# Stick-breaking attention scores: high/low operand split for the wider query blocks, with new staging buffers and slot table

A Trainium2 kernel in raw Bass, reviewed for correctness before it was run.

## The reference

~~~python
import math
import jax, jax.numpy as jnp
from jax import lax
import numpy as np
D_MODEL = 1024
BATCH = 1
SEQ = 512
DEPTH = 1
CHUNK = 64
D_MIX = D_MODEL
D_SSM = D_MIX // 2
D_ATT = D_MIX - D_SSM
SSM_GROUP = 16
N_SSM_GROUPS = D_SSM // SSM_GROUP
SSM_STATE = 64
HEAD_DIM = 64
N_HEADS = D_ATT // HEAD_DIM
LEFT_CHUNKS = 8
BAND = (LEFT_CHUNKS + 1) * CHUNK
MAX_REL = 128
D_FF = -(-8 * D_MODEL // (3 * 256)) * 256
D_IN = D_SSM + 3 * D_ATT
EPS = 1e-6
DT_MIN = 1e-3
DT_MAX = 1e-1
def rmsnorm(x, g):
    xf = x.astype(jnp.float32)
    y = xf * lax.rsqrt(jnp.mean(xf * xf, axis=-1, keepdims=True) + EPS)
    return (y * g.astype(jnp.float32)).astype(x.dtype)
def s5_mixer(u, lam_re, lam_im, log_dt, b_re, b_im, c_re, c_im, d_skip, w_glu, b_glu):
    bsz, seq, _ = u.shape
    f32 = jnp.float32
    uf = u.astype(f32).reshape(bsz, seq, N_SSM_GROUPS, SSM_GROUP)
    lam = lax.complex(lam_re.astype(f32), lam_im.astype(f32))
    dt = jnp.exp(log_dt.astype(f32))[:, None]
    lam_bar = jnp.exp(lam * dt)
    b_mat = lax.complex(b_re.astype(f32), b_im.astype(f32))
    b_bar = ((lam_bar - 1.0) / lam)[..., None] * b_mat
    bu = jnp.einsum('bsgh,gph->bsgp', uf.astype(jnp.complex64), b_bar)
    a = jnp.broadcast_to(lam_bar, bu.shape)
    def combine(left, right):
        a_l, b_l = left
        a_r, b_r = right
        return a_r * a_l, a_r * b_l + b_r
    _, states = lax.associative_scan(combine, (a, bu), axis=1)
    c_mat = lax.complex(c_re.astype(f32), c_im.astype(f32))
    y = jnp.einsum('bsgp,ghp->bsgh', states, c_mat).real + d_skip.astype(f32) * uf
    y = jax.nn.gelu(y.reshape(bsz, seq, D_SSM))
    y = y * jax.nn.sigmoid(y @ w_glu.astype(f32) + b_glu.astype(f32))
    return y.astype(u.dtype)
def chunked_attention(q, k, v, rel_bias):
    bsz, seq, _ = q.shape
    n_chunks = seq // CHUNK
    shp = (bsz, n_chunks, CHUNK, N_HEADS, HEAD_DIM)
    qc, kc, vc = q.reshape(shp), k.reshape(shp), v.reshape(shp)
    pad = ((0, 0), (LEFT_CHUNKS, 0), (0, 0), (0, 0), (0, 0))
    kp, vp = jnp.pad(kc, pad), jnp.pad(vc, pad)
    kb = jnp.concatenate([kp[:, j:j + n_chunks] for j in range(LEFT_CHUNKS + 1)], axis=2)
    vb = jnp.concatenate([vp[:, j:j + n_chunks] for j in range(LEFT_CHUNKS + 1)], axis=2)
    key_chunk = jnp.arange(n_chunks)[:, None] - LEFT_CHUNKS + (jnp.arange(BAND) // CHUNK)[None, :]
    valid = key_chunk >= 0
    rel = jnp.arange(BAND)[None, :] - LEFT_CHUNKS * CHUNK - jnp.arange(CHUNK)[:, None]
    idx = jnp.clip(rel, -MAX_REL, MAX_REL) + MAX_REL
    bias = rel_bias.astype(jnp.float32)[:, idx]
    scores = jnp.einsum('bnqhd,bnkhd->bhnqk', qc, kb).astype(jnp.float32) / math.sqrt(HEAD_DIM)
    scores = scores + bias[None, :, None, :, :]
    scores = jnp.where(valid[None, None, :, None, :], scores, -1e30)
    probs = jax.nn.softmax(scores, axis=-1)
    out = jnp.einsum('bhnqk,bnkhd->bnqhd', probs.astype(v.dtype), vb)
    return out.reshape(bsz, seq, D_ATT)
def first_inputs(seed: int = 0) -> dict:
    key = jax.random.key(seed)
    ks = jax.random.split(key, 24)
    f32 = jnp.float32
    L, G, P, H = DEPTH, N_SSM_GROUPS, SSM_STATE, SSM_GROUP
    def nrm(k, shape, scale):
        return jax.random.normal(k, shape, f32) * scale
    def gain(k, n):
        return 1.0 + 0.05 * jax.random.normal(k, (L, n), f32)
    lam_re = -0.5 + 0.01 * jax.random.normal(ks[3], (L, G, P), f32)
    lam_im = math.pi * jnp.arange(P, dtype=f32)[None, None, :] + 0.01 * jax.random.normal(ks[4], (L, G, P), f32)
    log_dt = jax.random.uniform(ks[5], (L, G), f32, math.log(DT_MIN), math.log(DT_MAX))
    return {
        "x": jax.random.normal(ks[0], (BATCH, SEQ, D_MODEL), f32),
        "norm_mix_g": gain(ks[1], D_MODEL),
        "w_in": nrm(ks[2], (L, D_MODEL, D_IN), D_MODEL ** -0.5),
        "ssm_lam_re": lam_re,
        "ssm_lam_im": lam_im,
        "ssm_log_dt": log_dt,
        "ssm_b_re": nrm(ks[6], (L, G, P, H), (2.0 * H) ** -0.5),
        "ssm_b_im": nrm(ks[7], (L, G, P, H), (2.0 * H) ** -0.5),
        "ssm_c_re": nrm(ks[8], (L, G, H, P), (2.0 * P) ** -0.5),
        "ssm_c_im": nrm(ks[9], (L, G, H, P), (2.0 * P) ** -0.5),
        "ssm_d": nrm(ks[10], (L, G, H), 1.0),
        "ssm_w_glu": nrm(ks[11], (L, D_SSM, D_SSM), D_SSM ** -0.5),
        "ssm_b_glu": nrm(ks[12], (L, D_SSM), 0.02),
        "attn_rel_bias": nrm(ks[13], (L, N_HEADS, 2 * MAX_REL + 1), 0.5),
        "norm_ssm_out_g": gain(ks[14], D_SSM),
        "norm_att_out_g": gain(ks[15], D_ATT),
        "w_out": nrm(ks[16], (L, D_MIX, D_MODEL), D_MIX ** -0.5),
        "norm_ffn_g": gain(ks[17], D_MODEL),
        "w_gate": nrm(ks[18], (L, D_MODEL, D_FF), D_MODEL ** -0.5),
        "w_up": nrm(ks[19], (L, D_MODEL, D_FF), D_MODEL ** -0.5),
        "w_down": nrm(ks[20], (L, D_FF, D_MODEL), D_FF ** -0.5),
        "norm_final_g": 1.0 + 0.05 * jax.random.normal(ks[21], (D_MODEL,), f32),
    }
def first_block(x, norm_mix_g, w_in, ssm_lam_re, ssm_lam_im, ssm_log_dt, ssm_b_re, ssm_b_im,
              ssm_c_re, ssm_c_im, ssm_d, ssm_w_glu, ssm_b_glu, attn_rel_bias,
              norm_ssm_out_g, norm_att_out_g, w_out, norm_ffn_g, w_gate, w_up, w_down,
              norm_final_g):
    for l in range(DEPTH):
        h = rmsnorm(x, norm_mix_g[l])
        proj = h @ w_in[l]
        u_ssm = proj[..., :D_SSM]
        q = proj[..., D_SSM:D_SSM + D_ATT]
        k = proj[..., D_SSM + D_ATT:D_SSM + 2 * D_ATT]
        v = proj[..., D_SSM + 2 * D_ATT:]
        y_ssm = s5_mixer(u_ssm, ssm_lam_re[l], ssm_lam_im[l], ssm_log_dt[l], ssm_b_re[l], ssm_b_im[l],
                         ssm_c_re[l], ssm_c_im[l], ssm_d[l], ssm_w_glu[l], ssm_b_glu[l])
        y_att = chunked_attention(q, k, v, attn_rel_bias[l])
        mixed = jnp.concatenate([rmsnorm(y_ssm, norm_ssm_out_g[l]),
                                 rmsnorm(y_att, norm_att_out_g[l])], axis=-1)
        x = x + mixed @ w_out[l]
        h2 = rmsnorm(x, norm_ffn_g[l])
        x = x + (jax.nn.silu(h2 @ w_gate[l]) * (h2 @ w_up[l])) @ w_down[l]
    return rmsnorm(x, norm_final_g)
DEPTH_2 = 4
N_MIXERS = 3
SB_HEAD_DIM = 128
SB_HEADS = D_MODEL // SB_HEAD_DIM
DIFF_HALF_DIM = 128
DIFF_HEADS = D_MODEL // (2 * DIFF_HALF_DIM)
MEM_HEAD_DIM = 64
MEM_HEADS = 4
MEM_LEN = 256
MEM_WIDTH = MEM_HEADS * MEM_HEAD_DIM
MIX_WIDTH = D_MODEL
IN_WIDTH = 3 * MIX_WIDTH + MEM_WIDTH
OUT_IN_WIDTH = MIX_WIDTH + MEM_WIDTH
CONV_WIDTH = 3
D_FF_2 = -(-8 * D_MODEL // (3 * 256)) * 256
BLOCK_Q = 128
N_DIFF = (DEPTH_2 + 1) // 3
N_CONV = DEPTH_2 // 3
NORM_EPS = 1e-6
HEAD_NORM_EPS = 1e-5
LAMBDA_STD = 0.1
def _rmsnorm(x, g, eps=NORM_EPS):
    xf = x.astype(jnp.float32)
    y = xf * lax.rsqrt(jnp.mean(xf * xf, axis=-1, keepdims=True) + eps)
    return (y * g.astype(jnp.float32)).astype(x.dtype)
def _heads(t, n_heads, d):
    b, s, _ = t.shape
    return t.reshape(b, s, n_heads, d).transpose(0, 2, 1, 3)
def _rev_cumsum(u):
    shp = u.shape
    nc = shp[-1] // BLOCK_Q
    uc = u.reshape(shp[:-1] + (nc, BLOCK_Q))
    r = jnp.arange(BLOCK_Q)
    tri = (r[:, None] >= r[None, :]).astype(u.dtype)
    within = jnp.einsum('...cj,js->...cs', uc, tri, precision=lax.Precision.HIGHEST)
    c = jnp.arange(nc)
    later = (c[:, None] > c[None, :]).astype(u.dtype)
    suffix = jnp.einsum('...k,kc->...c', within[..., 0], later,
                        precision=lax.Precision.HIGHEST)
    return (within + suffix[..., None]).reshape(shp)
def _stick_breaking(cols):
    b, seq, _ = cols.shape
    q = _heads(cols[..., :MIX_WIDTH], SB_HEADS, SB_HEAD_DIM) * (SB_HEAD_DIM ** -0.5)
    k = _heads(cols[..., MIX_WIDTH:2 * MIX_WIDTH], SB_HEADS, SB_HEAD_DIM)
    v = _heads(cols[..., 2 * MIX_WIDTH:], SB_HEADS, SB_HEAD_DIM)
    outs = []
    for i in range(seq // BLOCK_Q):
        end = (i + 1) * BLOCK_Q
        qb = q[:, :, i * BLOCK_Q:end]
        z = jnp.einsum('bhqd,bhkd->bhqk', qb, k[:, :, :end]).astype(jnp.float32)
        qpos = i * BLOCK_Q + jnp.arange(BLOCK_Q)
        mask = jnp.arange(end)[None, :] < qpos[:, None]
        u = jnp.where(mask, jax.nn.softplus(z), 0.0)
        a = jnp.where(mask, jnp.exp(z - _rev_cumsum(u)), 0.0)
        outs.append(jnp.einsum('bhqk,bhkd->bhqd', a.astype(v.dtype), v[:, :, :end]))
    o = jnp.concatenate(outs, axis=2)
    return o.transpose(0, 2, 1, 3).reshape(b, seq, MIX_WIDTH)
def _diff_attention(cols, lam_q1, lam_k1, lam_q2, lam_k2, g_head, layer_idx):
    b, seq, _ = cols.shape
    scale = DIFF_HALF_DIM ** -0.5
    qh = cols[..., :MIX_WIDTH].reshape(b, seq, DIFF_HEADS, 2, DIFF_HALF_DIM) * scale
    kh = cols[..., MIX_WIDTH:2 * MIX_WIDTH].reshape(b, seq, DIFF_HEADS, 2, DIFF_HALF_DIM)
    q1 = qh[..., 0, :].transpose(0, 2, 1, 3)
    q2 = qh[..., 1, :].transpose(0, 2, 1, 3)
    k1 = kh[..., 0, :].transpose(0, 2, 1, 3)
    k2 = kh[..., 1, :].transpose(0, 2, 1, 3)
    v = _heads(cols[..., 2 * MIX_WIDTH:], DIFF_HEADS, 2 * DIFF_HALF_DIM)
    lambda_init = 0.8 - 0.6 * math.exp(-0.3 * layer_idx)
    f32 = jnp.float32
    lam = (jnp.exp(jnp.sum(lam_q1.astype(f32) * lam_k1.astype(f32)))
           - jnp.exp(jnp.sum(lam_q2.astype(f32) * lam_k2.astype(f32))) + lambda_init)
    slopes = 2.0 ** (-8.0 * jnp.arange(1, DIFF_HEADS + 1, dtype=f32) / DIFF_HEADS)
    outs = []
    for i in range(seq // BLOCK_Q):
        end = (i + 1) * BLOCK_Q
        qpos = i * BLOCK_Q + jnp.arange(BLOCK_Q)
        dist = (qpos[:, None] - jnp.arange(end)[None, :]).astype(f32)
        mask = dist >= 0.0
        bias = -slopes[:, None, None] * dist
        def probs(qq, kk):
            s = jnp.einsum('bhqd,bhkd->bhqk', qq[:, :, i * BLOCK_Q:end],
                           kk[:, :, :end]).astype(f32) + bias
            return jax.nn.softmax(jnp.where(mask, s, -jnp.inf), axis=-1)
        a = probs(q1, k1) - lam * probs(q2, k2)
        outs.append(jnp.einsum('bhqk,bhkd->bhqd', a.astype(v.dtype), v[:, :, :end]))
    o = jnp.concatenate(outs, axis=2).transpose(0, 2, 1, 3)
    o = _rmsnorm(o, g_head, HEAD_NORM_EPS) * (1.0 - lambda_init)
    return o.reshape(b, seq, MIX_WIDTH)
def _short_conv(cols, conv_w):
    gate_b = cols[..., :MIX_WIDTH]
    gate_c = cols[..., MIX_WIDTH:2 * MIX_WIDTH]
    h = cols[..., 2 * MIX_WIDTH:]
    u = gate_c * h
    y = lax.conv_general_dilated(
        u, conv_w[:, None, :].astype(u.dtype),
        window_strides=(1,), padding=[(CONV_WIDTH - 1, 0)],
        dimension_numbers=('NWC', 'WIO', 'NWC'),
        feature_group_count=MIX_WIDTH)
    return gate_b * y
def _memory_attention(mq, mem_n, w_kv):
    b, seq, _ = mq.shape
    kv = mem_n @ w_kv
    km = kv[..., :MEM_WIDTH].reshape(b, MEM_LEN, MEM_HEADS, MEM_HEAD_DIM)
    vm = kv[..., MEM_WIDTH:].reshape(b, MEM_LEN, MEM_HEADS, MEM_HEAD_DIM)
    q = mq.reshape(b, seq, MEM_HEADS, MEM_HEAD_DIM)
    s = jnp.einsum('bshd,bmhd->bhsm', q, km).astype(jnp.float32) * MEM_HEAD_DIM ** -0.5
    p = jax.nn.softmax(s, axis=-1)
    o = jnp.einsum('bhsm,bmhd->bshd', p.astype(vm.dtype), vm)
    return o.reshape(b, seq, MEM_WIDTH)
def _swiglu(x, w_in, w_out):
    gu = x @ w_in
    return (jax.nn.silu(gu[..., :D_FF_2]) * gu[..., D_FF_2:]) @ w_out
def second_inputs(seed: int = 0) -> dict:
    key = jax.random.key(seed)
    ks = jax.random.split(key, 17)
    f32 = jnp.float32
    n = lambda k, shape, s: jax.random.normal(k, shape, f32) * s
    return {
        "x": n(ks[0], (BATCH, SEQ, D_MODEL), 1.0),
        "mem": n(ks[1], (BATCH, MEM_LEN, D_MODEL), 1.0),
        "g_mix": 1.0 + n(ks[2], (DEPTH_2, D_MODEL), 0.02),
        "w_in": n(ks[3], (DEPTH_2, D_MODEL, IN_WIDTH), D_MODEL ** -0.5),
        "w_mem_kv": n(ks[4], (DEPTH_2, D_MODEL, 2 * MEM_WIDTH), D_MODEL ** -0.5),
        "w_o": n(ks[5], (DEPTH_2, OUT_IN_WIDTH, D_MODEL), OUT_IN_WIDTH ** -0.5),
        "g_ffn": 1.0 + n(ks[6], (DEPTH_2, D_MODEL), 0.02),
        "w_ffn_in": n(ks[7], (DEPTH_2, D_MODEL, 2 * D_FF_2), D_MODEL ** -0.5),
        "w_ffn_out": n(ks[8], (DEPTH_2, D_FF_2, D_MODEL), D_FF_2 ** -0.5),
        "lam_q1": n(ks[9], (N_DIFF, DIFF_HALF_DIM), LAMBDA_STD),
        "lam_k1": n(ks[10], (N_DIFF, DIFF_HALF_DIM), LAMBDA_STD),
        "lam_q2": n(ks[11], (N_DIFF, DIFF_HALF_DIM), LAMBDA_STD),
        "lam_k2": n(ks[12], (N_DIFF, DIFF_HALF_DIM), LAMBDA_STD),
        "g_diff_head": 1.0 + n(ks[13], (N_DIFF, 2 * DIFF_HALF_DIM), 0.02),
        "conv_w": n(ks[14], (N_CONV, CONV_WIDTH, D_MODEL), CONV_WIDTH ** -0.5),
        "g_mem": 1.0 + n(ks[15], (D_MODEL,), 0.02),
        "g_final": 1.0 + n(ks[16], (D_MODEL,), 0.02),
    }
def second_block(x, mem, g_mix, w_in, w_mem_kv, w_o, g_ffn, w_ffn_in, w_ffn_out,
              lam_q1, lam_k1, lam_q2, lam_k2, g_diff_head, conv_w, g_mem, g_final):
    mem_n = _rmsnorm(mem, g_mem)
    for i in range(DEPTH_2):
        kind = i % N_MIXERS
        j = i // N_MIXERS
        hn = _rmsnorm(x, g_mix[i])
        proj = hn @ w_in[i]
        cols, mq = proj[..., :3 * MIX_WIDTH], proj[..., 3 * MIX_WIDTH:]
        if kind == 0:
            mix = _stick_breaking(cols)
        elif kind == 1:
            mix = _diff_attention(cols, lam_q1[j], lam_k1[j], lam_q2[j], lam_k2[j],
                                  g_diff_head[j], i)
        else:
            mix = _short_conv(cols, conv_w[j])
        mo = _memory_attention(mq, mem_n, w_mem_kv[i])
        x = x + jnp.concatenate([mix, mo], axis=-1) @ w_o[i]
        x = x + _swiglu(_rmsnorm(x, g_ffn[i]), w_ffn_in[i], w_ffn_out[i])
    return _rmsnorm(x, g_final)
def setup_inputs(seed=0):
    out = dict(first_inputs(seed))
    for name, value in second_inputs(seed + 1).items():
        if name != "x":
            out[name + "_2"] = value
    return out
def reference(
    x, norm_mix_g, w_in, ssm_lam_re, ssm_lam_im, ssm_log_dt, ssm_b_re, ssm_b_im, ssm_c_re,
    ssm_c_im, ssm_d, ssm_w_glu, ssm_b_glu, attn_rel_bias, norm_ssm_out_g, norm_att_out_g, w_out,
    norm_ffn_g, w_gate, w_up, w_down, norm_final_g, mem_2, g_mix_2, w_in_2, w_mem_kv_2, w_o_2,
    g_ffn_2, w_ffn_in_2, w_ffn_out_2, lam_q1_2, lam_k1_2, lam_q2_2, lam_k2_2, g_diff_head_2,
    conv_w_2, g_mem_2, g_final_2,
):
    x = first_block(
        x, norm_mix_g, w_in, ssm_lam_re, ssm_lam_im, ssm_log_dt, ssm_b_re, ssm_b_im, ssm_c_re,
        ssm_c_im, ssm_d, ssm_w_glu, ssm_b_glu, attn_rel_bias, norm_ssm_out_g, norm_att_out_g,
        w_out, norm_ffn_g, w_gate, w_up, w_down, norm_final_g,
    )
    return second_block(
        x, mem_2, g_mix_2, w_in_2, w_mem_kv_2, w_o_2, g_ffn_2, w_ffn_in_2, w_ffn_out_2,
        lam_q1_2, lam_k1_2, lam_q2_2, lam_k2_2, g_diff_head_2, conv_w_2, g_mem_2, g_final_2,
    )
_drawn_inputs = setup_inputs
def setup_inputs(seed=0):
    import zlib
    import numpy as np
    out = dict(_drawn_inputs(seed))
    spreads = {}
    factors = {'ssm_lam_re': 8.0,
     'ssm_b_glu': 6.737,
     'lam_k1_2': 8.0,
     'g_diff_head_2': 4.678,
     'g_mem_2': 8.0,
     'g_final_2': 2.741}
    for name, (base, spread) in spreads.items():
        noise = np.random.default_rng([zlib.crc32(name.encode()), seed]).standard_normal(out[name].shape)
        drawn = base * np.exp(spread * noise) if base else spread * noise
        out[name] = __import__('jax').numpy.asarray(drawn.astype(out[name].dtype))
    for name, factor in factors.items():
        out[name] = (out[name] * factor).astype(out[name].dtype)
    return out
~~~

## The kernel before

This version passed the check below.

Parts that the change does not touch are left out, as marked.

~~~python
import math
from contextlib import ExitStack
import concourse.bass as bass
from concourse import mybir
F32 = mybir.dt.float32
F32R = mybir.dt.float32r
ALU = mybir.AluOpType
ACT = mybir.ActivationFunctionType
AX = mybir.AxisListType
P = 128
T = 512
TT = T // P
D = 1024
KD = D // P
FF = 2816
KF = FF // P
DS = 512
GRP, HG, NS = 32, 16, 64
ST = GRP * NS // P
NH1, DH1 = 8, 64
MAXREL = 128
NL = 4
NH2, DH2 = 8, 128
MEM, MH, MD = 256, 4, 64
WIN2 = 3 * D + MH * MD
KO = (D + MH * MD) // P
BANK = 512
UNIT = 2048
NEG, BIG = -1e30, 3e38
EPS, HEPS = 1e-6, 1e-5
U_IN1, U_GLU, U_OUT1 = 0, 8, 9
U_GU1 = U_OUT1 + 4
U_DN1 = U_GU1 + 2 * (FF // 256)
U_KV = U_DN1 + 12
U_L0 = U_KV + 2 * NL
L_V, L_O, L_GU, L_DN = 9, 13, 21, 43
PER_LAYER = 55
UNITS = U_L0 + NL * PER_LAYER
ZK = {0: 0, 1: 512, 3: 896, 2: 1024}
ZQ = {0: 0, 2: 128, 3: 512, 1: 1024}
ZW = 1280
def wk(j):
    return T - P * j
def wq(i):
    return P * (i + 1)
C_MIX1, C_FFN1, C_FIN1, C_MIX2, C_FFN2, C_MEM, C_FIN2 = 0, 8, 16, 24, 56, 88, 96
C_SSM, C_ATT, C_BGLU, C_D, C_DIFF, C_LAM, C_END = 104, 108, 112, 116, 120, 122, 126
C_CONV = 126
def width(u):
    if not isinstance(u, int):
        return UNIT
    if U_DN1 <= u < U_KV:
        return 2 * 512 if (u - U_DN1) % 6 == 5 else UNIT
    o = (u - U_L0) % PER_LAYER
    if u < U_L0:
        return UNIT
    if L_O <= o < L_GU:
        return 5 * 256
    return 2 * 512 if o >= L_DN and (o - L_DN) % 6 == 5 else UNIT
MZ, MTR, MPV = ([f + 2 * h for h in range(4)] for f in (8, 11, 12))
KZ = [20, 24, 28, 32, 36, 40, 47, 52]
KTURN = [23, 27, 31, 35, 39, 43, 51, 55]
KPV = [25, 29, 33, 37, 41, 45, 53, 56]
DZ = [20, 28, 36, 48]
def at_slot(table, s, after=0):
    return [h for h, n in enumerate(table) if n is not None and n + after == s]
def has_h(r):
    return r not in (2, 11)
def h_index(r):
    return sum(has_h(q) for q in range(r))
def gain_col(r):
    if r == 0:
        return C_MIX1
    if r == 1:
        return C_FFN1
    if r % 2:
        return C_MIX2 + KD * ((r - 3) // 2)
    return C_FFN2 + KD * ((r - 4) // 2)
def loop(eng, n, body, peel=1):
    for i in range(peel):
        body(i)
    if n > peel:
        with eng.Fori(peel, n) as i:
            body(i)
def build(nc, A, out, ext_dram):
    with ExitStack() as ctx:
        sems = {}
        def S(name):
            if name not in sems:
                sems[name] = ctx.enter_context(nc.semaphore(name))
            return sems[name]
        top = [1152]
        def at(name, offset, shape, dt=F32):
# ... lines 94 to 145 left out
        skew = nc.dram_tensor("bias_skew", (NH1, P, 640), F32, kind="Internal").ap()
        assert top[0] <= 229344, top[0]
        NC = T // 4
# ... lines 149 to 190 left out
        ps = ctx.enter_context(nc.psum_tensor("ps", [P, 8 * BANK], F32))
# ... lines 192 to 220 left out
        def evictions(l):
            return L_O if l == 2 else 2 + 2 * (L_O - 2)
        def g_in(l):
            return G_L0 + sum(evictions(m) + 22 for m in range(l))
        def g_gu(l):
            return g_in(l) + evictions(l)
        def evicted(n, half):
            return n + 1 if n < 2 else 2 + 2 * (n - 2) + half + 1
        def sub_index(l, n):
# ... lines 230 to 236 left out
        def out_bank(l, t):
            return (4, 5, 0, 1, 6, 7, 2, 3)[t] if l == 1 else (4 + t) % 8
        def mix_index(l, slot):
            order = (0, 1, 8, 2, 3, 9, 4, 5, 6, 7) if l == 2 else (8, 9, 0, 1, 2, 3, 4, 5, 6, 7)
            return 8 + 10 * l + order.index(slot)
        prep = at("prep", place(20 * ST * 4), [P, 20, ST])
        pw_re = at("pw_re", A0 + 61440, [P, ST, 5])
        pw_neg = at("pw_neg", A0 + 61760, [P, ST, 5])
        pc_re = at("pc_re", A0 + 62080, [P, ST, 4])
        pc_im = at("pc_im", A0 + 62336, [P, ST, 4])
        rho4 = at("rho4", place(ST * 4), [P, ST])
        dcol = at("dcol", place(ST * 4), [P, ST])
        mask32 = at("mask32", place(32 * 4), [P, 32])
        assert top[0] <= 229344, top[0]
        pbuf = [at(f"pbuf{i}", H0 + 5120 * i, [P, ZW]) for i in range(2)]
        ptb = [at(f"ptb{i}", H0 + 10240 + 6144 * i, [P, ZW]) for i in range(2)]
        bsb = [rstd, sqacc]
        hacc = at("hacc", GS0, [P, T])
        hrst = at("hrst", GS0 + 2048, [P, T])
        yg = at("yg", H0 + 24576, [P, 4, T])
        gh = at("gh", A0, [P, 4, T], F32R)
        gl = at("gl", A0 + 8192, [P, 4, T], F32R)
        sig = at("sig", H0 + 16384, [P, 4, T])
        qp = [at(f"qp{i}", QKV2 + 12288 * i, [P, 2, T]) for i in range(2)]
        kp = [at(f"kp{i}", QKV2 + 12288 * i + 4096, [P, 2, T]) for i in range(2)]
        vp = [at(f"vp{i}", QKV2 + 12288 * i + 8192, [P, TT, 256]) for i in range(2)]
        TMP = QKV2 + 24576
        rest = at("rest", TMP, [P, ZW + 8])
        stick = at("stick", TMP + 5152, [P, ZW])
        sticks_t = at("sticks_t", TMP + 10272, [P, ZW])
        dp = [at(f"dp{i}", TMP + 5120 * i, [P, ZW]) for i in range(2)]
        dpt = at("dpt", TMP + 10240, [P, ZW])
        osq = [at(f"osq{i}", TMP + 15360 + 2048 * i, [P, T]) for i in range(2)]
        ors = at("ors", TMP + 19456, [P, T])
        dbias = at("dbias", TMP + 21504, [P, T])
        dneg = at("dneg", SQB0, [P, T])
        dist = at("dist", SQB0 + 2048, [P, T])
        mp = [at(f"mp{i}", A0 + (4 + 2 * i) * 2 * T * 4, [P, 4, MEM]) for i in range(2)]
        mt = at("mt", A0 + 5 * 2 * T * 4, [P, 2, T])
        cv = at("cv", SQB0, [P, T + 2])
        cy = [at(f"cy{i}", US0 + 2048 * i, [P, T]) for i in range(2)]
        def bc(ap2, n):
            m = ap2.shape[1]
            return ap2.rearrange("p (a m) -> p a m", a=1).broadcast_to([P, n, m])
        def bcl(ap2, n):
            m = ap2.shape[1]
            return ap2.rearrange("p (m a) -> p m a", a=1).broadcast_to([P, m, n])
        n_small = [0]
        LAMBDA_INIT = 0.8 - 0.6 * math.exp(-0.3)
        block = ctx.enter_context(nc.Block())
        @block.sync
        def _(sp):
            x_rows = A["x"][0].rearrange("(t p) d -> p t d", p=P)
            sp.dma_start(rows_a[C_MIX1:C_MIX1 + 8, :], A["norm_mix_g"][0].rearrange("(t p) -> t p", p=P)).then_inc(S("x_part0"), 16)
            sp.dma_start(xtok[:, :, 0:256], x_rows[:, :, 0:256]).then_inc(S("x_part0"), 16)
            for k, name in ((0, "ssm_lam_re"), (1, "ssm_lam_im")):
                sp.dma_start(rows_s[0:ST, k, :], A[name][0].rearrange("(i g) s -> i (g s)", g=2)).then_inc(S("ssm_loaded"), 16)
            sp.dma_start(ldt[0:ST, :], A["ssm_log_dt"][0].rearrange("(i g) -> i g", g=2)).then_inc(S("ssm_loaded"), 16)
            sp.dma_start(xtok[:, :, 256:512], x_rows[:, :, 256:512]).then_inc(S("x_part1"), 16)
            def load(slot, kn, cn, src, need):
                dst = raw[:, slot, 0:kn * cn].rearrange("p (k n) -> p k n", n=cn)
                if need is not None:
                    sp.wait_ge(lo_made, need)
                sp.dma_start(dst, src).then_inc(loaded[slot], 16)
            def pair_loop(n, u0, kn, cn, src_of, peel=0, per=2):
                def turn(i):
# ... lines 303 to 321 left out
            for half in range(2):
                dst = raw[:, 0, UNIT // 2 * half:UNIT // 2 * half + UNIT // 2].rearrange("p (k n) -> p k n", n=256)
                sp.dma_start(dst, w_in1[:, 4 * half:4 * half + 4, 0:256]).then_inc(loaded[0] if half else S("half_loaded"), 16)
            sp.dma_start(xtok[:, :, 512:1024], x_rows[:, :, 512:1024]).then_inc(S("x_part2"), 16)
            load(1, KD, 256, w_in1[:, :, 256:512], None)
            def small(dst, src):
                n_small[0] += 1
                sp.dma_start(dst, src).then_inc(S("small_loaded"), 16)
            def vec(c, name, n, w=None):
                v = A[name] if w is None else w
# ... lines 332 to 360 left out
            rows = bass.AP(tensor=ext_dram.tensor, offset=0, ap=[[640, NH1], [0, P], [1, 639]])
            sp.dma_start(skew[:, :, 0:639], rows).then_inc(S("skewed"), 16)
            for u in range(5, 8):
                in_unit(u)
            sp.wait_ge(S("skewed"), 16)
            def bias(h):
                if h >= 2:
                    sp.wait_ge(S("a1_s"), 4 * (h - 1))
                else:
                    sp.wait_ge(acc_free, 6)
                    sp.wait_ge(S("const_r"), 2)
                near = bass.AP(tensor=skew.tensor, offset=640 * P * h + 127, ap=[[639, P], [1, 448]])
# ... lines 373 to 414 left out
        def _(pool):
# ... lines 416 to 424 left out
            g.affine_select(out=ident[:, :], in_=ident[:, :], compare_op=ALU.not_equal, fill=1.0,
                            base=0, pattern=[[-1, P]], channel_multiplier=1).then_inc(const_ready, 1)
            g.affine_select(out=mask[:, :], in_=mask[:, :], compare_op=ALU.is_gt, fill=0.0,
                            base=0, pattern=[[-1, P]], channel_multiplier=1).then_inc(const_ready, 1)
            g.affine_select(out=upper[:, :], in_=upper[:, :], compare_op=ALU.is_gt, fill=1.0,
                            base=0, pattern=[[-1, P]], channel_multiplier=1).then_inc(const_ready, 1)
# ... lines 431 to 443 left out
            RND = 1.5 * 2.0 ** 23
# ... lines 445 to 542 left out
        def _(act):
# ... lines 544 to 682 left out
            def gelu(c):
# ... lines 684 to 686 left out
                act.wait_ge(S("ssm_y"), 4)
                a.activation(gh[:, c, :], yg[:, c, :], ACT.Copy).then_inc(S("gelu_hi"), 1)
            def tap_rows(half):
                act.wait_ge(S("k_added"), half + 1)
                taps = bank(4, 2 * BANK).rearrange("p (i n) -> p i n", i=8)
                for q in range(4):
                    rows = slice(32 * (3 - q), 32 * (3 - q) + 32)
                    a.activation(tm[rows, 8 * half:8 * half + 8, 32 * q:P], taps[rows, :, 0:P - 32 * q], ACT.Copy).then_inc(S("t_rows"), 1)
            def probs_out(h):
                act.wait_ge(S("a1_tr"), h + 1)
                if h >= 2:
                    act.wait_ge(S("a1_pv"), h // 2)
                a.activation(ptb[h % 2][:, :], bank(3, ZW), ACT.Copy).then_inc(S("a1_pt"), 1)
            def att_square(c):
                act.wait_ge(S("ssm_t"), 14 * 4)
# ... lines 702 to 708 left out
            def tokens_out(n):
# ... lines 710 to 712 left out
                src = bank(6).rearrange("p (i t r) -> p t i r", i=4, t=4)
                a.activation(ytok[:, :, :].rearrange("p t (i r) -> p t i r", i=4), src, ACT.Copy).then_inc(S("ytok_ready"), 1)
            def features_out(n):
                act.wait_ge(S("ssm_ytr"), n + 1)
                a.activation(yg[:, n, :], bank(6 if n else 7), ACT.Copy).then_inc(S("yg_ready"), 1)
            def exponentials(t):
                for i in range(4):
# ... lines 720 to 723 left out
            def scaled(t):
                act.wait_ge(S("a1_rec"), t + 1)
                for i in range(4):
                    z = pbuf[t % 2][:, ZQ[i]:ZQ[i] + wq(i)]
                    a.activation(z, z, ACT.Copy, scale=rec[:, t % 2, i:i + 1]).then_inc(S("a1_p"), 1)
            for t in range(NH1):
                exponentials(t)
# ... lines 731 to 761 left out
            for c in range(4):
                act.wait_ge(S("hn_y"), c + 1)
                a.activation(act2[:, 4 + c, 0, :], ya[:, c, :], ACT.Copy).then_inc(mix_hi, 1)
            for c in range(4):
                if c < 3:
# ... lines 767 to 777 left out
            for c in range(4):
                act.wait_ge(S("hn_y"), 4 + c + 1)
                a.activation(act2[:, c, 0, :].rearrange("p (c t) -> p t c", t=4), yg[:, c, :].rearrange("p (t c) -> p t c", t=4),
                             ACT.Copy).then_inc(mix_hi, 1)
            ahead(U_OUT1)
            ahead(U_OUT1 + 1)
# ... lines 784 to 796 left out
            def kv_out(n):
                act.wait_ge(unit_used, U_KV + n + 1)
                b = kv_bank(n) * BANK
                src = ps[:, b:b + 2 * BANK].rearrange("p (a n) -> p a n", a=2)[:, :, 0:MEM]
                a.activation((km, vm)[n % 2][:, n // 2, :, :], src, ACT.Copy).then_inc(S("kv_taken"), 1)
            ahead(U_KV)
            kv_out(0)
# ... lines 804 to 815 left out
                    act.wait_ge(S("m_tr"), m - 1)
                for i in range(4):
                    a.activation(mp[h % 2][:, i, :], src[:, MEM * i:MEM * (i + 1)], ACT.Exp, bias=ngm[:, h % 2, i:i + 1],
                                 scale=MD ** -0.5, accum_out=sums[:, h % 2, i:i + 1]).then_inc(S("m_exp"), 1)
            def memory_turned(l, h, b):
                m = MH * l + h
                act.wait_ge(S("m_tr"), m + 1)
                if m:
                    act.wait_ge(S("m_pv"), m)
                a.activation(mt[:, :, :], ps[:, b * BANK:(b + 2) * BANK].rearrange("p (a n) -> p a n", a=2),
                             ACT.Copy).then_inc(S("m_pt"), 1)
            def memory_high(l, f):
                act.wait_ge(S("m_pv"), MH * l + 2 * f + 2)
                a.activation(act2[:, 8 + f, 0, :], bank(memory_bank(l, f)), ACT.Copy).then_inc(mix_hi, 1)
            def memory_step(n):
                if n in (6, 10):
                    memory_high(2, (n - 6) // 4)
                if n % 2 == 0 and 2 <= n <= 8:
                    memory_exp(2, (n - 2) // 2, bank(4, 2 * BANK))
                if n % 2 and 3 <= n <= 9:
                    memory_turned(2, (n - 3) // 2, 4)
            def memory_slot(l, s):
                for h in at_slot(MZ, s):
                    memory_exp(l, h, bank(6, 2 * BANK))
                for h in at_slot(MTR, s):
                    memory_turned(l, h, 0)
                for h in at_slot(MPV, s, 1):
                    if h % 2:
                        memory_high(l, h // 2)
            def stick_slot(idx, s):
                for h in at_slot(KZ, s):
                    act.wait_ge(S("k_z"), NH2 * idx + h + 1)
                    a.activation(rest[:, 0:ZW], ps[:, 0:ZW], ACT.Sigmoid, scale=-1.0).then_inc(S("k_rest"), 1)
                    a.activation(stick[:, :], ps[:, 0:ZW], ACT.Sigmoid).then_inc(S("k_stick"), 1)
                for h in at_slot(KPV, s, 1):
                    act.wait_ge(S("k_o"), NH2 * idx + h + 1)
                    a.activation(act2[:, h, 0, :], bank(3), ACT.Copy).then_inc(mix_hi, 1)
                for h in at_slot(KTURN, s):
                    n = NH2 * idx + h
                    act.wait_ge(S("k_tr"), n + 1)
                    if n:
                        act.wait_ge(S("k_o"), n)
                    a.activation(sticks_t[:, :], ps[:, 0:ZW], ACT.Copy).then_inc(S("k_at"), 1)
            def differential_slot(s):
                if s == DZ[0]:
                    act.wait_ge(S("d_lamsum"), 1)
                    a.activation(lam[:, 2:4], bank(3, 2), ACT.Exp).then_inc(S("d_lamexp"), 1)
                for c in range(2):
                    for hd in at_slot(DZ, s, 1 + c):
                        act.wait_ge(S("d_ngm"), 2 * hd + c + 1)
                        for i in range(4):
                            z = dp[c][:, ZQ[i]:ZQ[i] + wq(i)]
                            a.activation(z, z, ACT.Exp, bias=ngm[:, c, i:i + 1],
                                         accum_out=sums[:, c, i:i + 1]).then_inc(S("d_exp"), 1)
                for hd in at_slot(DZ, s, 5):
                    act.wait_ge(S("d_tr"), hd + 1)
                    if hd:
                        act.wait_ge(S("d_pv"), hd)
                    a.activation(dpt[:, :], ps[:, 0:ZW], ACT.Copy).then_inc(S("d_pt"), 1)
                for hd in at_slot(DZ, s, 6):
                    act.wait_ge(S("d_pv"), hd + 1)
# ... lines 877 to 883 left out
                for hd in at_slot(DZ, s, 8):
                    for d in range(2):
                        act.wait_ge(S("d_on"), 2 * hd + d + 1)
                        a.activation(act2[:, 2 * hd + d, 0, :], us[:, d, :], ACT.Copy).then_inc(mix_hi, 1)
            def slot_step(l, s):
                memory_slot(l, s)
# ... lines 890 to 893 left out
            def conv_step(n):
                if n in (4, 7, 10, 13):
                    for t in (2 * ((n - 4) // 3), 2 * ((n - 4) // 3) + 1):
                        act.wait_ge(S("c_y"), t + 1)
                        a.activation(act2[:, t, 0, :], cy[t % 2][:, :], ACT.Copy).then_inc(mix_hi, 1)
            for l in range(NL):
                u0 = u_layer(l)
# ... lines 901 to 932 left out
            for t in range(3):
                a.activation(otok[:, t, 512:1024], bank(4 + t), ACT.Copy, scale=rstdc[:, t:t + 1]).then_inc(S("out_second"), 1)
        @block.vector
        def _(dve):
# ... lines 937 to 942 left out
            def low(u, i=0, per=0):
# ... lines 944 to 951 left out
                v.tensor_tensor(wlo[:, u % 2, 0:n], raw[:, u % 2, 0:n], whi[:, u % 2, 0:n].bitcast(F32),
                                ALU.subtract).then_inc(lo_made, 1)
            def lows(first, last):
                for u in range(first, last):
                    low(u)
            def residual(r, wait, src, mode, before={}, after={}, flush=(), amid={}):
                def finish(t):
                    if has_h(r):
                        hn = KD * h_index(r) + t
                        dve.wait_ge(h_hi, hn + 1)
                        v.scalar_tensor_tensor(out=hl[:, t, :], in0=x[:, t, :], scalar=col(gain_col(r) + t),
                                               in1=hh[:, t, :].bitcast(F32), op0=ALU.mult,
                                               op1=ALU.subtract).then_inc(h_ready, 1)
                def add_square(t):
                    n = squares(r, t)
# ... lines 967 to 1288 left out
            def att_low(c):
                dve.wait_ge(mix_hi, c + 1)
                v.tensor_tensor(act2[:, 4 + c, 1, :], ya[:, c, :], act2[:, 4 + c, 0, :].bitcast(F32), ALU.subtract).then_inc(mix_ready, 1)
            def gelu_low(c):
                dve.wait_ge(S("gelu_hi"), c + 1)
                v.tensor_tensor(gl[:, c, :], yg[:, c, :], gh[:, c, :].bitcast(F32), ALU.subtract).then_inc(S("gelu_lo"), 1)
            half_sum(0, 0)
            dve.wait_ge(S("ssm_y"), 4)
# ... lines 1297 to 1321 left out
            for c in range(4):
                dve.wait_ge(mix_hi, 4 + c + 1)
                hi, lo = (act2[:, c, k, :].rearrange("p (c t) -> p t c", t=4) for k in range(2))
                v.tensor_tensor(lo, yg[:, c, :].rearrange("p (t c) -> p t c", t=4), hi.bitcast(F32), ALU.subtract).then_inc(mix_ready, 1)
            lows(U_OUT1 + 2, U_OUT1 + 4)
            def out1_ready(t):
# ... lines 1328 to 1339 left out
            def memory_low_halves(ks):
                for k in ks:
                    dve.wait_ge(S("mem_hi"), k + 1)
                    v.scalar_tensor_tensor(out=ml[:, k, :], in0=bank(k % 4, MEM), scalar=col(C_MEM + k),
                                           in1=mh[:, k, :].bitcast(F32), op0=ALU.mult, op1=ALU.subtract).then_inc(S("mem_ready"), 1)
            def second_half():
                lows(U_DN1 + 8, U_DN1 + 11)
# ... lines 1347 to 1357 left out
            def mix_low(slot, src, n):
                dve.wait_ge(mix_hi, n + 1)
                v.tensor_tensor(act2[:, slot, 1, :], src, act2[:, slot, 0, :].bitcast(F32), ALU.subtract).then_inc(mix_ready, 1)
            def memory_max(l, h, src):
                m = MH * l + h
                dve.wait_ge(S("m_z"), m + 1)
                link(v.tensor_reduce(mx[:, h % 2, :], src.rearrange("p (i n) -> p i n", i=4), AX.X, ALU.max))
                v.tensor_scalar(ngm[:, h % 2, :], mx[:, h % 2, :], -(MD ** -0.5), None, ALU.mult).then_inc(S("m_ngm"), 1)
            def memory_scale(l, h):
                dve.wait_ge(S("m_exp"), 4 * (MH * l + h + 1))
                link(v.reciprocal(rec[:, h % 2, :], sums[:, h % 2, :]))
                v.tensor_tensor(mp[h % 2][:, :, :], mp[h % 2][:, :, :], bcl(rec[:, h % 2, :], MEM), ALU.mult).then_inc(S("m_p"), 1)
            def memory_low(l, f):
                mix_low(8 + f, bank(memory_bank(l, f)), mix_index(l, 8 + f))
            def memory_step(n):
                if n in (6, 10):
                    memory_low(2, (n - 6) // 4)
                if n % 2 == 0 and 2 <= n <= 8:
                    memory_max(2, (n - 2) // 2, bank(4, 2 * BANK))
                    memory_scale(2, (n - 2) // 2)
            def memory_slot(l, s):
                for h in at_slot(MZ, s):
                    memory_max(l, h, bank(6, 2 * BANK))
                for h in at_slot(MZ, s, 1):
                    memory_scale(l, h)
                for h in at_slot(MPV, s, 2 if s < 19 else 1):
                    if h % 2:
                        memory_low(l, h // 2)
            def stick_slot(idx, m0, s):
                if s == KZ[0]:
                    link(v.memset(rest[:, ZW:ZW + 8], 1.0))
                for h in at_slot(KZ, s, 1):
                    n = NH2 * idx + h
                    dve.wait_ge(S("k_rest"), n + 1)
                    for b0, step in ((ZQ[0], 384), (ZQ[3] + 384, 256)):
                        d = bass.AP(tensor=rest[:, :].tensor, offset=b0, ap=[[ZW + 8, P], [step, 2], [1, P]])
                        v.tensor_tensor(d, d, bc(upper[:, :], 2), ALU.max).then_inc(S("k_open"), 1)
                    dve.wait_ge(S("k_open"), 2 * (n + 1))
                    for i in range(4):
                        r = rest[:, ZQ[i]:ZQ[i] + wq(i)][:, ::-1]
                        v.tensor_tensor_scan(out=r, data0=r, data1=ones[:, 0:1].broadcast_to([P, wq(i)]), initial=1.0,
                                             op0=ALU.mult, op1=ALU.mult).then_inc(S("k_left"), 1)
                    dve.wait_ge(S("k_stick"), n + 1)
                    for b0, step in ((ZQ[0], 384), (ZQ[3] + 384, 256)):
                        d = bass.AP(tensor=stick[:, :].tensor, offset=b0, ap=[[ZW, P], [step, 2], [1, P]])
                        v.tensor_tensor(d, d, bc(mask[:, :], 2), ALU.mult).then_inc(S("k_past"), 1)
                    dve.wait_ge(S("k_left"), 4 * (n + 1))
                    dve.wait_ge(S("k_past"), 2 * (n + 1))
                    v.tensor_tensor(stick[:, :], stick[:, :], rest[:, 1:ZW + 1], ALU.mult).then_inc(S("k_a"), 1)
                for h in at_slot(KPV, s, 2):
                    mix_low(h, bank(3), m0 + 2 + h)
            def lambda_and_distance():
                for c in range(2):
                    v.tensor_tensor(lam[:, c:c + 1], col(C_LAM + 2 * c), col(C_LAM + 2 * c + 1), ALU.mult).then_inc(S("d_lam"), 1)
                link(v.tensor_reduce(lam[:, 5:6], mask[:, :], AX.X, ALU.add))
                link(v.tensor_scalar(lam[:, 5:6], lam[:, 5:6], float(T - P + 1), None, ALU.add))
                link(v.tensor_tensor_scan(out=dist[:, :], data0=ones[:, 0:1].broadcast_to([P, T]),
                                          data1=minus[:, 0:1].broadcast_to([P, T]), initial=lam[:, 5:6],
                                          op0=ALU.mult, op1=ALU.add))
                link(v.tensor_scalar(dneg[:, :], dist[:, :], 0.0, NEG, ALU.is_lt, ALU.mult))
            def head_bias(hd):
                link(v.scalar_tensor_tensor(out=dbias[:, :], in0=dist[:, :], scalar=-2.0 ** (-8.0 * (hd + 1) / 4),
                                            in1=dneg[:, :], op0=ALU.mult, op1=ALU.add))
            def differential_slot(m0, s):
# ... lines 1422 to 1425 left out
                for c in range(2):
                    for hd in at_slot(DZ, s, c):
# ... lines 1428 to 1431 left out
                        for i in range(4):
                            v.tensor_tensor(dp[c][:, ZQ[i]:ZQ[i] + wq(i)], ps[:, ZQ[i]:ZQ[i] + wq(i)],
                                            dbias[:, T - wq(i):T], ALU.add).then_inc(S("d_s"), 1)
                        for i in range(4):
                            dve.wait_ge(S("d_s"), 4 * m + i + 1)
                            v.tensor_reduce(mx[:, c, i:i + 1], dp[c][:, ZQ[i]:ZQ[i] + wq(i)], AX.X, ALU.max).then_inc(S("d_mx"), 1)
                        dve.wait_ge(S("d_mx"), 4 * (m + 1))
                        v.tensor_scalar(ngm[:, c, :], mx[:, c, :], -1.0, None, ALU.mult).then_inc(S("d_ngm"), 1)
# ... lines 1440 to 1477 left out
            def conv_step(n):
# ... lines 1479 to 1481 left out
                if n in (3, 6, 9, 12):
                    dve.wait_ge(acc_free, g_in(2) + n + 1)
                    for t in (2 * (n // 3) - 2, 2 * (n // 3) - 1):
                        if t:
# ... lines 1486 to 1497 left out
                        v.tensor_tensor(y, y, q2[:, t, :], ALU.mult).then_inc(S("c_y"), 1)
            def out_pair(g, dst, scale=1.0):
                src = ps[:, 2 * BANK * (g % 2):2 * BANK * (g % 2) + 2 * BANK].rearrange("p (a n) -> p a n", a=2)
                v.scalar_tensor_tensor(out=dst, in0=src, scalar=scale, in1=bc(rstd[:, :], 2),
                                       op0=ALU.mult, op1=ALU.mult).then_inc(acc_free, 1)
            for l in range(NL):
                u0 = u_layer(l)
# ... lines 1505 to 1519 left out
                else:
                    dve.wait_ge(unit_used, u0 + 2)
                    out_pair(1, qp[0][:, :, :], DH2 ** -0.5)
                    def out_half(n, half):
# ... lines 1524 to 1531 left out
                        else:
                            ins = v.scalar_tensor_tensor(out=(qp, kp)[stream][p % 2][:, half, :], in0=bank(4 + half),
                                                         scalar=1.0 if stream else DH2 ** -0.5, in1=rstd[:, :],
                                                         op0=ALU.mult, op1=ALU.mult)
                        ins.then_inc(acc_free, 1)
                    for n in range(2, L_O):
                        if n > 2:
# ... lines 1539 to 1586 left out
        def _(pe):
# ... lines 1588 to 1615 left out
            XH, XL = (lambda k: hh[:, k, :]), (lambda k: hl[:, k, :])
            AH, AL = (lambda k: act2[:, k, 0, :]), (lambda k: act2[:, k, 1, :])
# ... lines 1618 to 1903 left out
            def swiglu(s, u0, gc, r):
                first_turn(r, u0, 4, 0)
                with pe.Fori(1, FF // 256) as i:
                    for j in range(2):
                        unit_ready(u0 + j, i, 2)
                        pe.wait_ge(acc_free, i * 2 + (gc + j - 1))
                        feature_tiles((u0 + j) % 2, lambda c: bank(4 + 2 * j + c), XH, XL)[1].then_inc(unit_used, 1)
                def down(i):
# ... lines 1912 to 1989 left out
            def memory_slot(l, s):
                for h in at_slot(MPV, s):
                    if h == 0:
                        pe.wait_ge(acc_free, g_in(l) + 2)
                    memory_values(l, h)
                for h in at_slot(MZ, s):
                    if h:
                        pe.wait_ge(S("m_exp"), 4 * (MH * l + h))
                    else:
                        pe.wait_ge(acc_free, g_in(l) + 1)
                    memory_scores(l, h, 6)
                for h in at_slot(MTR, s):
                    if h:
                        pe.wait_ge(S("m_pt"), MH * l + h)
                    memory_turn(l, h, 0)
            def stick_slot(l, s):
                base, m0 = NH2 * (l // 3), 8 + 10 * l
                for h in at_slot(KPV, s):
                    pe.wait_ge(S("k_at"), base + h + 1)
                    if h:
                        pe.wait_ge(mix_ready, m0 + 2 + h)
                    pe.wait_ge(acc_free, g_in(l) + evicted(3 + 3 * (h // 2), 1))
                    for j in range(4):
                        e = mm(bank(3, T - P * j, P * j), vp[h // 2 % 2][:, j, P * (h % 2):P * (h % 2) + P],
                               sticks_t[:, ZK[j]:ZK[j] + wk(j)], start=j == 0, stop=j == 3, skip_group_check=True)
                    e.then_inc(S("k_o"), 1)
                for h in at_slot(KTURN, s):
                    pe.wait_ge(S("k_a"), base + h + 1)
                    for j in (0, 1, 3, 2):
                        for i in range(j, 4):
                            o = ZK[j] + P * (i - j)
                            e = tr(ps[:, o:o + P], stick[:, ZQ[i] + P * j:ZQ[i] + P * j + P], ident[:, :])
                    e.then_inc(S("k_tr"), 1)
                for h in at_slot(KZ, s):
                    if h:
                        pe.wait_ge(S("k_at"), base + h)
                    else:
                        pe.wait_ge(mix_ready, m0 + 2)
                    pe.wait_ge(acc_free, g_in(l) + evicted(2 + 3 * (h // 2), h % 2))
                    q, k = qp[h // 2 % 2], kp[h // 2 % 2]
                    for i in (0, 2, 3, 1):
                        e = mm(ps[:, ZQ[i]:ZQ[i] + wq(i)], q[:, h % 2, P * i:P * i + P], k[:, h % 2, 0:wq(i)],
                               start=i != 2, stop=True, skip_group_check=True)
                    e.then_inc(S("k_z"), 1)
            def differential_slot(m0, s):
                g0 = g_in(1)
                if s == DZ[0] - 1:
                    pe.wait_ge(S("d_lam"), 2)
                    pe.wait_ge(mix_ready, m0 + 1)
                    mm(bank(3, 2), ones[:, :], lam[:, 0:2], start=True, stop=True).then_inc(S("d_lamsum"), 1)
                for hd in at_slot(DZ, s, 7):
                    pe.wait_ge(S("d_sq"), 3 * (hd + 1))
                    if hd:
                        pe.wait_ge(S("d_sd"), hd)
                    else:
                        pe.wait_ge(S("d_lamexp"), 1)
                    mm(bank(3), ones[:, :], osq[0][:, :], start=True, stop=True).then_inc(S("d_ssum"), 1)
                for hd in at_slot(DZ, s, 6):
                    pe.wait_ge(S("d_pt"), hd + 1)
                    if hd:
                        pe.wait_ge(S("d_on"), 2 * hd)
                    pe.wait_ge(acc_free, g0 + evicted(3 + 3 * hd, 1))
                    for d in range(2):
                        for j in range(4):
                            e = mm(bank(6 + d, T - P * j, P * j), vp[hd % 2][:, j, P * d:P * d + P],
                                   dpt[:, ZK[j]:ZK[j] + wk(j)], start=j == 0, stop=j == 3, skip_group_check=True)
                    e.then_inc(S("d_pv"), 1)
                for hd in at_slot(DZ, s, 5):
                    pe.wait_ge(S("d_p"), 8 * (hd + 1))
                    for j in (0, 1, 3, 2):
                        for i in range(j, 4):
                            o = ZK[j] + P * (i - j)
                            e = tr(ps[:, o:o + P], dp[0][:, ZQ[i] + P * j:ZQ[i] + P * j + P], ident[:, :])
                    e.then_inc(S("d_tr"), 1)
                for c in range(2):
                    for hd in at_slot(DZ, s, c):
# ... lines 2066 to 2070 left out
                        else:
                            pe.wait_ge(mix_ready, m0 + 2)
                        pe.wait_ge(acc_free, g0 + evicted(2 + 3 * hd, c))
                        for i in (0, 2, 3, 1):
                            e = mm(ps[:, ZQ[i]:ZQ[i] + wq(i)], qp[hd % 2][:, c, P * i:P * i + P], kp[hd % 2][:, c, 0:wq(i)],
# ... lines 2076 to 2098 left out
            for l in range(NL):
# ... lines 2100 to 2103 left out
                for n in range(2, L_O):
                    unit_ready(u0 + n)
                    if l == 2:
                        pe.wait_ge(acc_free, g0 + n - 1)
                        feature_tiles((u0 + n) % 2, lambda c: bank(2 * (n % 2) + c), XH, XL)[1].then_inc(unit_used, 1)
                        memory_step(n)
                        continue
                    for q in range(4):
                        slot_step(l, 4 * n + q)
                        if n > 2 and q % 2 == 0:
                            pe.wait_ge(acc_free, g0 + evicted(n - 1, q // 2))
                        e = quarter((u0 + n) % 2, (n - 1) % 3, q)
                        if q == 1:
# ... lines 2117 to 2131 left out
                for j in range(2):
                    u = u0 + L_O + j
                    for c in range(2):
                        if l != 2:
                            slot_step(l, 4 * L_O + 2 * j + c)
                        if j == 0:
                            pe.wait_ge(acc_free, g0 + evictions(l) - 1 + c)
                            pe.wait_ge(mix_ready, mix_index(l, 4) + 1)
                        unit_ready(u)
# ... lines 2141 to 2173 left out
_INS = [
# ... lines 2175 to 2180 left out
def kernel(**inputs):
# ... lines 2182 to 2187 left out
    for name in _INS:
        a = _np.ascontiguousarray(inputs[name])
        arrays[f"in_{name}"] = a
        aps[name] = nc.dram_tensor(f"in_{name}", a.shape, _mybir.dt.from_np(a.dtype), kind="ExternalInput").ap()
    out = nc.dram_tensor("out_dram", (T, D), _mybir.dt.float32, kind="ExternalOutput").ap()
    ext_dram = nc.dram_tensor("bias_rows", (NH1, 640), _mybir.dt.float32, kind="Internal").ap()
# ... lines 2194 to 2197 left out
~~~

## The change

The change computes the two widest score blocks of each stick-breaking head (query blocks 2 and 3) as three products of split F32R operands instead of one fp32 product. ScalarE rounds the head's q and k into `qk_hi` and VectorE subtracts to form `qk_lo`. TensorE then calls `three` for those blocks and keeps the plain fp32 matmul for blocks 0 and 1. A new table `KQK` stages the split two slots ahead of each head's score slot.

~~~diff
--- before.py
+++ after.py
@@ -59,8 +59,9 @@
     return 2 * 512 if o >= L_DN and (o - L_DN) % 6 == 5 else UNIT
 MZ, MTR, MPV = ([f + 2 * h for h in range(4)] for f in (8, 11, 12))
 KZ = [20, 24, 28, 32, 36, 40, 47, 52]
 KTURN = [23, 27, 31, 35, 39, 43, 51, 55]
+KQK = [18, 22, 26, 30, 34, 38, 45, 50]
 KPV = [25, 29, 33, 37, 41, 45, 53, 56]
 DZ = [20, 28, 36, 48]
 def at_slot(table, s, after=0):
     return [h for h, n in enumerate(table) if n is not None and n + after == s]
@@ -263,8 +264,9 @@
         TMP = QKV2 + 24576
         rest = at("rest", TMP, [P, ZW + 8])
         stick = at("stick", TMP + 5152, [P, ZW])
         sticks_t = at("sticks_t", TMP + 10272, [P, ZW])
+        qk_hi, qk_lo = (at(f"qk_{n}", TMP + 15392 + 4096 * k, [P, 2, T], F32R) for k, n in enumerate(("hi", "lo")))
         dp = [at(f"dp{i}", TMP + 5120 * i, [P, ZW]) for i in range(2)]
         dpt = at("dpt", TMP + 10240, [P, ZW])
         osq = [at(f"osq{i}", TMP + 15360 + 2048 * i, [P, T]) for i in range(2)]
         ors = at("ors", TMP + 19456, [P, T])
@@ -842,8 +844,15 @@
                 for h in at_slot(MPV, s, 1):
                     if h % 2:
                         memory_high(l, h // 2)
             def stick_slot(idx, s):
+                for h in at_slot(KQK, s):
+                    n, l = NH2 * idx + h, 3 * idx
+                    act.wait_ge(acc_free, g_in(l) + evicted(2 + 3 * (h // 2), h % 2))
+                    if n:
+                        act.wait_ge(S("k_z"), n)
+                    for m, b in enumerate((qp, kp)):
+                        a.activation(qk_hi[:, m, :], b[h // 2 % 2][:, h % 2, :], ACT.Copy).then_inc(S("qk_hi"), 1)
                 for h in at_slot(KZ, s):
                     act.wait_ge(S("k_z"), NH2 * idx + h + 1)
                     a.activation(rest[:, 0:ZW], ps[:, 0:ZW], ACT.Sigmoid, scale=-1.0).then_inc(S("k_rest"), 1)
                     a.activation(stick[:, :], ps[:, 0:ZW], ACT.Sigmoid).then_inc(S("k_stick"), 1)
@@ -1385,8 +1394,13 @@
                         memory_low(l, h // 2)
             def stick_slot(idx, m0, s):
                 if s == KZ[0]:
                     link(v.memset(rest[:, ZW:ZW + 8], 1.0))
+                for h in at_slot(KQK, s):
+                    for m, b in enumerate((qp, kp)):
+                        dve.wait_ge(S("qk_hi"), 2 * (NH2 * idx + h) + m + 1)
+                        v.tensor_tensor(qk_lo[:, m, :], b[h // 2 % 2][:, h % 2, :], qk_hi[:, m, :].bitcast(F32),
+                                        ALU.subtract).then_inc(S("qk_lo"), 1)
                 for h in at_slot(KZ, s, 1):
                     n = NH2 * idx + h
                     dve.wait_ge(S("k_rest"), n + 1)
                     for b0, step in ((ZQ[0], 384), (ZQ[3] + 384, 256)):
@@ -2026,11 +2040,15 @@
                     else:
                         pe.wait_ge(mix_ready, m0 + 2)
                     pe.wait_ge(acc_free, g_in(l) + evicted(2 + 3 * (h // 2), h % 2))
                     q, k = qp[h // 2 % 2], kp[h // 2 % 2]
+                    pe.wait_ge(S("qk_lo"), 2 * (base + h + 1))
                     for i in (0, 2, 3, 1):
-                        e = mm(ps[:, ZQ[i]:ZQ[i] + wq(i)], q[:, h % 2, P * i:P * i + P], k[:, h % 2, 0:wq(i)],
-                               start=i != 2, stop=True, skip_group_check=True)
+                        dst, rows = ps[:, ZQ[i]:ZQ[i] + wq(i)], slice(P * i, P * i + P)
+                        if i > 1:
+                            three(dst, qk_hi[:, 0, rows], qk_lo[:, 0, rows], qk_hi[:, 1, 0:wq(i)], qk_lo[:, 1, 0:wq(i)], i != 2, True)
+                            continue
+                        e = mm(dst, q[:, h % 2, rows], k[:, h % 2, 0:wq(i)], start=True, stop=True, skip_group_check=True)
                     e.then_inc(S("k_z"), 1)
             def differential_slot(m0, s):
                 g0 = g_in(1)
                 if s == DZ[0] - 1:
~~~

## The check

The check is the build for the chip, then a run in the instruction-level simulator with its race detector on. The run must end, and the outputs must be finite and agree with the reference within bounds. The ways it can end:

A. it passes
B. a data race: two accesses to the same memory (SBUF, PSUM or DRAM) that nothing orders, a PSUM bank conflict among them
C. a semaphore race: a wait that different increments can meet, or an increment or clear that is not ordered with a wait and can change what the wait sees
D. deadlock or hang: instructions wait on each other for ever, whether the build finds the cycle, the simulator stops, or the run times out
E. NaN or inf turns up in an output or on the way
F. wrong values: finite, but they differ from the reference by more than the check allows
G. a read of memory that was never written or still holds another tile's data, or an access out of bounds
H. the build refuses the kernel: no space, an operand or instruction that the hardware rules do not allow, or a check of the builder such as low-precision accumulation
I. the chip stops the program with an error

## The review, before the run

**Hand-off and reuse of `qk_hi` / `qk_lo`.** ScalarE writes `qk_hi` after `act.wait_ge(S("k_z"), n)`, so all earlier heads' scores have finished. VectorE waits for `2 * (NH2 * idx + h) + m + 1` and then writes `qk_lo`. TensorE waits for `2 * (base + h + 1)`. Each head adds two to each semaphore, so the values match over both stick layers (16 heads, final count 32). VectorE's read of `qk_hi` is ordered before the next overwrite through `qk_lo`, then `k_z`. One copy of the buffers is enough.

**Readiness and reuse of q and k.** ScalarE waits for `g_in(l) + evicted(2 + 3 * (h // 2), h % 2)`, the eviction of that head's k half. The q of the pair was evicted three units earlier. The new readers of `qp`/`kp` finish before `k_z`, so the existing protection against overwriting still covers them.

**PSUM.** Block 0 starts bank 0 in columns 0–127. Block 2 uses columns 128–511 with start false, so its first product overwrites cleared bits and the next two add. This agrees with the Trainium skill's PSUM page, which says the start flag clears the bits of the whole bank. Block 3 owns bank 1 and block 1 owns bank 2. The last instruction is still the plain matmul for block 1, so `e.then_inc(S("k_z"), 1)` marks the end of everything. Whether `three` skips the group check is not visible.

**Space.** `qk_hi` covers TMP+15392 to 19488 and `qk_lo` covers 19488 to 23584. The stick buffers end at 15392, so nothing of this layer kind overlaps. The differential layer's `dbias` ends at 23552, so the new extent is 32 bytes longer. The region's size is not shown, so a small overlap with a neighbour remains possible.

**Numerics.** The hi·hi, lo·hi and hi·lo scheme matches the kernel's other projections, and the dropped lo·lo term is small. `ACT.Copy` into F32R and the subtraction through `.bitcast(F32)` follow the existing `gh`/`gl` pattern.

**Slot order, the place that deserves the least trust.** VectorE now blocks on ScalarE at slot `KQK[h]`, and ScalarE blocks there on `acc_free`, which VectorE itself raises in `out_half`. So the eviction must come earlier than that slot in VectorE's own program.

The k of pair p is unit n = 2+3p. TensorE completes half 0 with the quarter at slot 4n+1 and half 1 at slot 4n+3.

- Pair 0 is complete at slots 9 and 11; it is split at 18 and 22. Safe.
- Pair 1 is complete at 21 and 23; it is split at 26 and 30. Safe.
- Pair 2 is complete at 33 and 35; it is split at 34 and 38. Safe if half 0 is evicted before slot 34.
- Pair 3 is complete at 45 and 47; it is split at **45** and 50.

Head 6 is the problem. On TensorE the quarter of slot 45 follows `slot_step(l, 45)`, and `out_half(11, 0)` can run only after that quarter. The natural VectorE order evicts half 0 after its slot 4n+1 step or just before slot 4n+2, as `if n > 2:` suggests half 1 is evicted at the head of the next unit.

With that order VectorE sits in slot 45 waiting for `qk_hi` ≥ 13. ScalarE sits in slot 45 waiting for `acc_free` ≥ g_in+21, from `evicted(11, 0)` = 2+18+0+1. The increment lies behind VectorE's own wait. TensorE then stops at slot 47 on `qk_lo` ≥ 14.

The old code did not have this ring. TensorE alone waited for that eviction, at slot 47, and VectorE next needed head 6 at slot 48. Only an eviction placed before VectorE's slot 45 step would save the new version. Those lines are not shown, and such a placement would make VectorE idle for TensorE ahead of its own slot work.

Chances: A 30, B 7, C 1, D 52, E 1, F 4, G 1, H 3, I 1.

Forecast: D

## The result

The version deadlocked.

~~~text
DeadlockException: Deadlock detected!
simulate(): machine quiescent with 17 timeline(s) still parked — deadlock:
  core 0 I-16382: parked on SemWait { wait: SyncWait { sync_type: semaphore, id: 96, ant_name: Some("barrier_Pool_Activation_PE_DVE_SP_gather"), wait_mode: sem_ge_imm, wait_value: Some(4), wait_reg: None }, receive_overhead_ns: 8 }
  core 0 I-16403: parked on SemWait { wait: SyncWait { sync_type: semaphore, id: 103, ant_name: Some("lo_made"), wait_mode: sem_ge_reg, wait_value: None, wait_reg: Some("SP_tmp_447") }, receive_overhead_ns: 0 }
  core 0 I-2080: parked on SemWait { wait: SyncWait { sync_type: semaphore, id: 105, ant_name: Some("acc_free"), wait_mode: sem_ge_imm, wait_value: Some(49), wait_reg: None }, receive_overhead_ns: 4 }
  core 0 I-4237: parked on SemWait { wait: SyncWait { sync_type: semaphore, id: 206, ant_name: Some("qk_hi"), wait_mode: sem_ge_imm, wait_value: Some(13), wait_reg: None }, receive_overhead_ns: 7 }
  core 0 I-4239: parked on DeviceAcquire { device: Engine { engine: DVE, component: WAIT_STAGE }, role: OTHER, parts: DeviceParts { mask: 65535, mode: 0 } }
  core 0 I-4241: parked on DeviceAcquire { device: Engine { engine: DVE, component: WAIT_STAGE }, role: OTHER, parts: DeviceParts { mask: 65535, mode: 0 } }
  core 0 I-4243: parked on DeviceAcquire { device: Engine { engine: DVE, component: WAIT_STAGE }, role: OTHER, parts: DeviceParts { mask: 65535, mode: 0 } }
  core 0 I-4245: parked on DeviceAcquire { device: Engine { engine: DVE, component: WAIT_STAGE }, role: OTHER, parts: DeviceParts { mask: 65535, mode: 0 } }
  core 0 I-4247: parked on DeviceAcquire { device: Engine { engine: DVE, component: WAIT_STAGE }, role: OTHER, parts: DeviceParts { mask: 65535, mode: 0 } }
  core 0 I-4249: parked on DeviceAcquire { device: Engine { engine: DVE, component: WAIT_STAGE }, role: OTHER, parts: DeviceParts { mask: 65535, mode: 0 } }
  core 0 I-4250: parked on DeviceAcquire { device: Engine { engine: DVE, component: WAIT_STAGE }, role: OTHER, parts: DeviceParts { mask: 65535, mode: 0 } }
  core 0 I-4252: parked on DeviceAcquire { device: Engine { engine: DVE, component: WAIT_STAGE }, role: OTHER, parts: DeviceParts { mask: 65535, mode: 0 } }
  core 0 I-4257: parked on DeviceAcquire { device: Engine { engine: DVE, component: ISSUE_QUEUE }, role: OTHER, parts: DeviceParts { mask: 65535, mode: 0 } }
  core 0 I-9640: parked on SemWait { wait: SyncWait { sync_type: semaphore, id: 105, ant_name: Some("acc_free"), wait_mode: sem_ge_imm, wait_value: Some(49), wa
~~~

## The repair

A later version passed the same check. Against the failing version:

~~~diff
--- before.py
+++ after.py
@@ -54,19 +54,19 @@
     o = (u - U_L0) % PER_LAYER
     if u < U_L0:
         return UNIT
     if L_O <= o < L_GU:
         return 5 * 256
     return 2 * 512 if o >= L_DN and (o - L_DN) % 6 == 5 else UNIT
 MZ, MTR, MPV = ([f + 2 * h for h in range(4)] for f in (8, 11, 12))
 KZ = [20, 24, 28, 32, 36, 40, 47, 52]
 KTURN = [23, 27, 31, 35, 39, 43, 51, 55]
-KQK = [18, 22, 26, 30, 34, 38, 45, 50]
+KQK = [18, 22, 26, 30, 34, 38, 46, 50]
 KPV = [25, 29, 33, 37, 41, 45, 53, 56]
 DZ = [20, 28, 36, 48]
 def at_slot(table, s, after=0):
     return [h for h, n in enumerate(table) if n is not None and n + after == s]
 def has_h(r):
     return r not in (2, 11)
 def h_index(r):
     return sum(has_h(q) for q in range(r))
 def gain_col(r):
~~~

## Why

The fault is one entry of the new table, `KQK = [18, 22, 26, 30, 34, 38, 45, 50]`: the 45 for head 6. It makes VectorE wait for ScalarE at slot 45, while ScalarE is waiting for an eviction that stands later in VectorE's own program.

Head 6 uses the first half of pair 3. Its k half is half 0 of unit n = 2 + 3·3 = 11. TensorE runs `slot_step(l, 4 * n + q)` and then the quarter, so unit 11 fills slots 44 to 47. Half 0 is complete only after the quarter of slot 45.

ScalarE, code order at slot 45:
1. `act.wait_ge(acc_free, g_in(l) + evicted(2 + 3 * (h // 2), h % 2))`. Here `evicted(11, 0)` is 2 + 2·9 + 0 + 1 = 21.
2. The wait on `k_z`.
3. The two copies that raise `qk_hi` to 13 and 14.

VectorE, code order (the place of step 2 is inferred, since those lines are left out):
1. The slot 45 step, with `dve.wait_ge(S("qk_hi"), 2 * (NH2 * idx + h) + m + 1)`. For head 6 of the first stick layer with m = 0 this is 13.
2. The eviction of half 0 of unit 11, which raises `acc_free` to the value in question.
3. The slot 46 step.

So VectorE, in its slot 45 step, waits for a copy that ScalarE has not issued. ScalarE stands before that copy and waits for an eviction that VectorE has not reached. The ring has two members.

The message agrees. One wait is on `qk_hi` for 13, with further VectorE instructions queued behind it. Two waits are on `acc_free` for 49, which is 28 + 21 and so fits a first-layer base of 28. The second fits TensorE in its slot 47 step, where the same `acc_free` wait stands before `pe.wait_ge(S("qk_lo"), 2 * (base + h + 1))`. TensorE would then be a bystander. The `lo_made` wait and the barrier wait also look like consequences.

The wait for 13 puts the hang in the first stick layer, since the second would ask for 29. It also shows that VectorE got past heads 0 to 5. Head 4 is the useful comparison: its split is at slot 34 = 4·8 + 2, and its k half is half 0 of unit 8. So half 0 is evicted before VectorE's step at slot 4n + 2. Head 6 was placed at 4·11 + 1, one slot too early.

The repair changes only 45 to 46. Slot 46 is 4·11 + 2, the same relative place as head 4. VectorE now evicts half 0 before it waits for `qk_hi`, so ScalarE's wait can be met. TensorE's `KZ` slot for head 6 is still 47, so the split comes in time. This cures the cycle: no wait was removed or weakened, and VectorE's end of the hand-off moved behind the eviction in its own program.

The staging buffers, the `three` products, the start flags and the semaphore counts have nothing to do with it. They stand unchanged in the version that passed.

The evidence does not settle some details. The lines that place `out_half` among VectorE's slots are left out; their position between the steps of slots 45 and 46 is inferred from the two runs. The message does not name the engine behind each `acc_free` wait, and it is cut off.

## On a chip

Yes, a chip would be expected to hang: each engine follows its own instruction stream and meets the others only through semaphores, and neither wait can be met in any timing. The Trainium skill's page "Debugging Trainium Hangs" lists an unsatisfiable set of semaphore waits among the causes of kernel hangs. No hardware run is shown.

## The review in hindsight

The forecast of D was right, and for the right cause. The deciding step was to place every head's split slot against the slots in which its k half is produced. That singled out head 6: its split at 45 equals 4·11 + 1, and the review says of the eviction that "The increment lies behind VectorE's own wait." Of the numbers it gave, `qk_hi` ≥ 13 matches the message, and `acc_free` ≥ g_in+21 fits its 49 if the base is 28.

The review put the q of a pair three units before its k. Unit 1 fills `qp[0]`, and k and v are units 2+3p and 3+3p, so q is one unit before k; it is still earlier, and the conclusion holds. One detail of the hang was also wrong: "TensorE then stops at slot 47 on `qk_lo` ≥ 14." In TensorE's `KZ` step the `acc_free` wait for the same eviction stands before the new `qk_lo` wait, so TensorE would park on `acc_free` first. The second wait for 49 in the message fits that. The printed order of the two lines would have shown it, and the ring itself is unaffected.

The 32-byte concern about the end of `qk_lo` did not bear out: the passing version keeps the same buffers.

## What to carry to other kernels

When a change makes an engine wait at a new point of its program, list what the awaited engine itself waits for, and check that none of it comes, directly or through further engines, from later code of the first engine. In hand-scheduled slot tables, work out each entry against the slot where its input is produced and the slot where it is evicted. An uneven entry, here the seventh of eight, can break a relation that all the others keep. Counts that match do not show that the order can be met.
